# Ordering of the first pair's attention scores on TensorE against the eviction of the first value quad from PSUM

A Trainium2 kernel in raw Bass, reviewed for correctness before it was run.

## The reference

~~~python
import jax, jax.numpy as jnp
from jax import lax
import numpy as np
D_MODEL = 1024
BATCH = 1
SEQ = 512
DEPTH = 2
N_A = DEPTH // 2
N_B = DEPTH - N_A
N_HEADS = 16
HEAD_DIM = D_MODEL // N_HEADS
CONV_W = 3
D_FF = 2816
Q_BLOCK = 128
EPS = 1e-6
def rmsnorm(x, g):
    xf = x.astype(jnp.float32)
    y = xf * lax.rsqrt(jnp.mean(xf * xf, axis=-1, keepdims=True) + EPS)
    return (y * g).astype(x.dtype)
def causal_dwconv(u, w):
    width = w.shape[0]
    s = u.shape[1]
    up = jnp.pad(u, ((0, 0), (width - 1, 0), (0, 0)))
    return sum(up[:, i:i + s] * w[i] for i in range(width))
def short_conv_mixer(xn, w_in, conv_w, w_out):
    proj = xn @ w_in
    b, c, h = jnp.split(proj, 3, axis=-1)
    u = causal_dwconv(c * h, conv_w)
    return (b * u) @ w_out
def conv_ffn(xn, w_up, conv_w, w_down):
    up = xn @ w_up
    a, g = jnp.split(up, 2, axis=-1)
    a = causal_dwconv(a, conv_w)
    return (jax.nn.silu(a) * g) @ w_down
def forgetting_attention(q, k, v, c):
    bsz, nh, s_len, hd = q.shape
    nb = s_len // Q_BLOCK
    scale = hd ** -0.5
    qb = q.reshape(bsz, nh, nb, Q_BLOCK, hd).transpose(2, 0, 1, 3, 4)
    cb = c.reshape(bsz, nh, nb, Q_BLOCK).transpose(2, 0, 1, 3)
    kpos = jnp.arange(s_len)
    def one_block(args):
        q_i, c_i, i = args
        s = jnp.einsum('bhqd,bhkd->bhqk', q_i, k, preferred_element_type=jnp.float32) * scale
        s = s + c_i[..., None] - c[:, :, None, :]
        qpos = i * Q_BLOCK + jnp.arange(Q_BLOCK)
        s = jnp.where(kpos[None, :] <= qpos[:, None], s, -jnp.inf)
        p = jax.nn.softmax(s, axis=-1)
        return jnp.einsum('bhqk,bhkd->bhqd', p.astype(v.dtype), v)
    o = lax.map(one_block, (qb, cb, jnp.arange(nb)))
    return o.transpose(1, 0, 3, 2, 4).reshape(bsz, s_len, nh * hd)
def first_inputs(seed: int = 0) -> dict:
    key = jax.random.key(seed)
    ks = jax.random.split(key, 17)
    f32 = jnp.float32
    out_scale = (2 * DEPTH) ** -0.5
    def nrm(k, shape, scale):
        return jax.random.normal(k, shape, f32) * scale
    def gain(k, shape):
        return 1.0 + 0.02 * jax.random.normal(k, shape, f32)
    x = nrm(ks[0], (BATCH, SEQ, D_MODEL), 1.0)
    attn_norm = gain(ks[1], (DEPTH, D_MODEL))
    ffn_norm = gain(ks[2], (DEPTH, D_MODEL))
    a_w_in = nrm(ks[3], (N_A, D_MODEL, 3 * D_MODEL), D_MODEL ** -0.5)
    a_conv = nrm(ks[4], (N_A, CONV_W, D_MODEL), CONV_W ** -0.5)
    a_w_out = nrm(ks[5], (N_A, D_MODEL, D_MODEL), out_scale * D_MODEL ** -0.5)
    kv_norm = gain(ks[6], (D_MODEL,))
    w_kvf = jnp.concatenate([
        nrm(ks[7], (D_MODEL, 2 * D_MODEL), D_MODEL ** -0.5),
        nrm(ks[8], (D_MODEL, N_HEADS), 0.1 * D_MODEL ** -0.5),
    ], axis=1)
    b_f = jax.random.uniform(ks[9], (N_HEADS,), f32, 1.0, 6.0)
    k_norm = gain(ks[10], (HEAD_DIM,))
    b_w_qg = nrm(ks[11], (N_B, D_MODEL, 2 * D_MODEL), D_MODEL ** -0.5)
    q_norm = gain(ks[12], (N_B, HEAD_DIM))
    b_w_out = nrm(ks[13], (N_B, D_MODEL, D_MODEL), out_scale * D_MODEL ** -0.5)
    ffn_w_up = nrm(ks[14], (DEPTH, D_MODEL, 2 * D_FF), D_MODEL ** -0.5)
    ffn_conv = nrm(ks[15], (DEPTH, CONV_W, D_FF), CONV_W ** -0.5)
    ffn_w_down = nrm(ks[16], (DEPTH, D_FF, D_MODEL), out_scale * D_FF ** -0.5)
    return {"x": x, "attn_norm": attn_norm, "ffn_norm": ffn_norm,
            "a_w_in": a_w_in, "a_conv": a_conv, "a_w_out": a_w_out,
            "kv_norm": kv_norm, "w_kvf": w_kvf, "b_f": b_f, "k_norm": k_norm,
            "b_w_qg": b_w_qg, "q_norm": q_norm, "b_w_out": b_w_out,
            "ffn_w_up": ffn_w_up, "ffn_conv": ffn_conv, "ffn_w_down": ffn_w_down}
def first_block(x, attn_norm, ffn_norm, a_w_in, a_conv, a_w_out, kv_norm, w_kvf, b_f,
              k_norm, b_w_qg, q_norm, b_w_out, ffn_w_up, ffn_conv, ffn_w_down):
    bsz, s_len, d = x.shape
    k = v = c = None
    for l in range(DEPTH):
        if l < N_A:
            xn = rmsnorm(x, attn_norm[l])
            x = x + short_conv_mixer(xn, a_w_in[l], a_conv[l], a_w_out[l])
        else:
            if l == N_A:
                h = rmsnorm(x, kv_norm)
                kvf = h @ w_kvf
                k_s = kvf[..., :d].reshape(bsz, s_len, N_HEADS, HEAD_DIM)
                v_s = kvf[..., d:2 * d].reshape(bsz, s_len, N_HEADS, HEAD_DIM)
                f_logit = (kvf[..., 2 * d:] + b_f).astype(jnp.float32)
                k = rmsnorm(k_s, k_norm).transpose(0, 2, 1, 3)
                v = v_s.transpose(0, 2, 1, 3)
                c = jnp.cumsum(jax.nn.log_sigmoid(f_logit), axis=1).transpose(0, 2, 1)
            j = l - N_A
            xn = rmsnorm(x, attn_norm[l])
            qg = xn @ b_w_qg[j]
            q = rmsnorm(qg[..., :d].reshape(bsz, s_len, N_HEADS, HEAD_DIM), q_norm[j])
            q = q.transpose(0, 2, 1, 3)
            o = forgetting_attention(q, k, v, c)
            o = o * jax.nn.sigmoid(qg[..., d:])
            x = x + o @ b_w_out[j]
        xn = rmsnorm(x, ffn_norm[l])
        x = x + conv_ffn(xn, ffn_w_up[l], ffn_conv[l], ffn_w_down[l])
    return x
DEPTH_2 = 1
GLA_HEADS = 4
GLA_DK = D_MODEL // 2 // GLA_HEADS
GLA_DV = D_MODEL // GLA_HEADS
GLA_QK_W = GLA_HEADS * GLA_DK
GLA_V_W = GLA_HEADS * GLA_DV
GLA_GATE_RANK = 16
GLA_GATE_NORMALIZER = 16.0
GLA_LOG_GATE_MIN = -0.5
GLA_CHUNK = 64
SWA_HEADS = 8
SWA_KV_HEADS = 2
SWA_HEAD_DIM = 128
SWA_Q_W = SWA_HEADS * SWA_HEAD_DIM
SWA_KV_W = SWA_KV_HEADS * SWA_HEAD_DIM
SWA_WINDOW = 128
SWA_BLOCK = 128
ROPE_THETA = 10000.0
D_FF_2 = -(-8 * D_MODEL // (3 * 256)) * 256
NORM_EPS = 1e-6
IN_SPLITS = (GLA_QK_W, GLA_QK_W, GLA_V_W, GLA_V_W, GLA_GATE_RANK, GLA_GATE_RANK,
             SWA_Q_W, SWA_KV_W, SWA_KV_W, D_MODEL, D_MODEL)
D_IN = sum(IN_SPLITS)
def _rms_norm(x, g):
    xf = x.astype(jnp.float32)
    y = xf * lax.rsqrt(jnp.mean(xf * xf, axis=-1, keepdims=True) + NORM_EPS)
    return (y * g.astype(jnp.float32)).astype(x.dtype)
def _rope(x, pos):
    half = x.shape[-1] // 2
    inv_freq = ROPE_THETA ** (-jnp.arange(half, dtype=jnp.float32) / half)
    ang = pos.astype(jnp.float32)[:, None] * inv_freq[None, :]
    cos = jnp.cos(ang)[None, :, None, :]
    sin = jnp.sin(ang)[None, :, None, :]
    x1, x2 = x[..., :half], x[..., half:]
    return jnp.concatenate([x1 * cos - x2 * sin, x2 * cos + x1 * sin], axis=-1)
def _gla_direction(q, k, v, log_g, include_diag):
    bsz, nh, s, dk = q.shape
    dv = v.shape[-1]
    c = GLA_CHUNK
    n = s // c
    q = q.reshape(bsz, nh, n, c, dk)
    k = k.reshape(bsz, nh, n, c, dk)
    log_g = log_g.reshape(bsz, nh, n, c, dk)
    v = v.reshape(bsz, nh, n, c, dv)
    b = jnp.cumsum(log_g, axis=3)
    b_last = b[:, :, :, -1:, :]
    q_dec = q * jnp.exp(b)
    k_inv = k * jnp.exp(-b)
    k_tail = k * jnp.exp(b_last - b)
    mask = jnp.tril(jnp.ones((c, c), dtype=bool), k=0 if include_diag else -1)
    scores = jnp.where(mask, jnp.einsum("bhncd,bhnmd->bhncm", q_dec, k_inv), 0.0)
    o_intra = jnp.einsum("bhncm,bhnme->bhnce", scores, v)
    chunk_kv = jnp.einsum("bhnmd,bhnme->nbhde", k_tail, v)
    chunk_decay = jnp.exp(jnp.moveaxis(b_last[:, :, :, 0, :], 2, 0))
    def step(state, inp):
        kv_n, dec_n = inp
        return dec_n[..., None] * state + kv_n, state
    _, states = lax.scan(step, jnp.zeros((bsz, nh, dk, dv), q.dtype), (chunk_kv, chunk_decay))
    o_inter = jnp.einsum("bhncd,nbhde->bhnce", q_dec, states)
    return (o_intra + o_inter).reshape(bsz, nh, s, dv)
def _gla_branch(q, k, v, r, lr_f, lr_b, up_f, bias_f, up_b, bias_b, out_g):
    bsz, s, _ = q.shape
    f32 = jnp.float32
    def heads(t, d):
        return t.astype(f32).reshape(bsz, s, GLA_HEADS, d).transpose(0, 2, 1, 3)
    def log_gate(lr, up, bias):
        z = lr.astype(f32) @ up.astype(f32) + bias.astype(f32)
        lg = jnp.maximum(jax.nn.log_sigmoid(z) / GLA_GATE_NORMALIZER, GLA_LOG_GATE_MIN)
        return heads(lg, GLA_DK)
    qh = heads(q, GLA_DK) * (GLA_DK ** -0.5)
    kh = heads(k, GLA_DK)
    vh = heads(v, GLA_DV)
    o_fwd = _gla_direction(qh, kh, vh, log_gate(lr_f, up_f, bias_f), True)
    flip = lambda t: jnp.flip(t, axis=2)
    o_bwd = flip(_gla_direction(flip(qh), flip(kh), flip(vh),
                                flip(log_gate(lr_b, up_b, bias_b)), False))
    o = _rms_norm(o_fwd + o_bwd, out_g)
    o = o.transpose(0, 2, 1, 3).reshape(bsz, s, GLA_V_W)
    return (o * jax.nn.silu(r.astype(f32))).astype(q.dtype)
def _swa_branch(q, k, v, q_g, k_g, sinks):
    bsz, s, _ = q.shape
    f32 = jnp.float32
    hd, hkv, blk = SWA_HEAD_DIM, SWA_KV_HEADS, SWA_BLOCK
    grp = SWA_HEADS // SWA_KV_HEADS
    n = s // blk
    pos = jnp.arange(s)
    q = _rope(_rms_norm(q.astype(f32).reshape(bsz, s, SWA_HEADS, hd), q_g), pos)
    k = _rope(_rms_norm(k.astype(f32).reshape(bsz, s, hkv, hd), k_g), pos)
    v = v.astype(f32).reshape(bsz, s, hkv, hd)
    def context(t):
        tp = jnp.pad(t, ((0, 0), (blk, blk), (0, 0), (0, 0)))
        return jnp.concatenate(
            [tp[:, o * blk:o * blk + s].reshape(bsz, n, blk, hkv, hd) for o in range(3)], axis=2)
    kc, vc = context(k), context(v)
    qb = q.reshape(bsz, n, blk, hkv, grp, hd)
    scores = jnp.einsum("bnqhgd,bnkhd->bnhgqk", qb, kc) * (hd ** -0.5)
    q_off = jnp.arange(blk)
    k_off = jnp.arange(3 * blk) - blk
    in_window = jnp.abs(k_off[None, :] - q_off[:, None]) <= SWA_WINDOW
    k_abs = jnp.arange(n)[:, None] * blk + k_off[None, :]
    in_seq = (k_abs >= 0) & (k_abs < s)
    mask = in_window[None, :, :] & in_seq[:, None, :]
    scores = jnp.where(mask[None, :, None, None], scores, -jnp.inf)
    sink = sinks.astype(f32).reshape(1, 1, hkv, grp, 1, 1)
    m = jnp.maximum(scores.max(axis=-1, keepdims=True), sink)
    p = jnp.exp(scores - m)
    denom = p.sum(axis=-1, keepdims=True) + jnp.exp(sink - m)
    o = jnp.einsum("bnhgqk,bnkhd->bnqhgd", p / denom, vc)
    return o.reshape(bsz, s, SWA_Q_W)
def second_inputs(seed: int = 0) -> dict:
    key = jax.random.key(seed)
    ks = jax.random.split(key, 20)
    f32 = jnp.float32
    nrm = lambda k, shape, scale: jax.random.normal(k, shape, f32) * scale
    gain = lambda k, d: 1.0 + 0.02 * jax.random.normal(k, (DEPTH_2, d), f32)
    return {
        "x": nrm(ks[0], (BATCH, SEQ, D_MODEL), 1.0),
        "norm_mix_g": gain(ks[1], D_MODEL),
        "w_in": nrm(ks[2], (DEPTH_2, D_MODEL, D_IN), D_MODEL ** -0.5),
        "gla_gate_up_fwd": nrm(ks[3], (DEPTH_2, GLA_GATE_RANK, GLA_QK_W), GLA_GATE_RANK ** -0.5),
        "gla_gate_bias_fwd": nrm(ks[4], (DEPTH_2, GLA_QK_W), 0.02),
        "gla_gate_up_bwd": nrm(ks[5], (DEPTH_2, GLA_GATE_RANK, GLA_QK_W), GLA_GATE_RANK ** -0.5),
        "gla_gate_bias_bwd": nrm(ks[6], (DEPTH_2, GLA_QK_W), 0.02),
        "gla_out_norm_g": gain(ks[7], GLA_DV),
        "w_o_gla": nrm(ks[8], (DEPTH_2, GLA_V_W, D_MODEL), GLA_V_W ** -0.5),
        "swa_q_norm_g": gain(ks[9], SWA_HEAD_DIM),
        "swa_k_norm_g": gain(ks[10], SWA_HEAD_DIM),
        "swa_sinks": nrm(ks[11], (DEPTH_2, SWA_HEADS), 0.5),
        "w_o_swa": nrm(ks[12], (DEPTH_2, SWA_Q_W, D_MODEL), SWA_Q_W ** -0.5),
        "w_out": nrm(ks[13], (DEPTH_2, D_MODEL, D_MODEL), D_MODEL ** -0.5),
        "norm_ffn_g": gain(ks[14], D_MODEL),
        "w_ffn_in": nrm(ks[15], (DEPTH_2, D_MODEL, 2 * D_FF_2), D_MODEL ** -0.5),
        "w_ffn_out": nrm(ks[16], (DEPTH_2, D_FF_2, D_MODEL), D_FF_2 ** -0.5),
    }
def second_block(x, norm_mix_g, w_in, gla_gate_up_fwd, gla_gate_bias_fwd, gla_gate_up_bwd,
              gla_gate_bias_bwd, gla_out_norm_g, w_o_gla, swa_q_norm_g, swa_k_norm_g,
              swa_sinks, w_o_swa, w_out, norm_ffn_g, w_ffn_in, w_ffn_out):
    split_at = tuple(int(i) for i in np.cumsum(IN_SPLITS)[:-1])
    for l in range(DEPTH_2):
        h = _rms_norm(x, norm_mix_g[l])
        proj = h @ w_in[l]
        (g_q, g_k, g_v, g_r, g_lr_f, g_lr_b,
         s_q, s_k, s_v, gate_a, gate_b) = jnp.split(proj, split_at, axis=-1)
        y_gla = _gla_branch(g_q, g_k, g_v, g_r, g_lr_f, g_lr_b,
                            gla_gate_up_fwd[l], gla_gate_bias_fwd[l],
                            gla_gate_up_bwd[l], gla_gate_bias_bwd[l],
                            gla_out_norm_g[l]) @ w_o_gla[l]
        y_swa = _swa_branch(s_q, s_k, s_v, swa_q_norm_g[l], swa_k_norm_g[l],
                            swa_sinks[l]).astype(x.dtype) @ w_o_swa[l]
        merged = jax.nn.sigmoid(gate_a) * y_gla + jax.nn.sigmoid(gate_b) * y_swa
        x = x + merged @ w_out[l]
        h2 = _rms_norm(x, norm_ffn_g[l])
        gu = h2 @ w_ffn_in[l]
        ff_gate, ff_up = gu[..., :D_FF_2], gu[..., D_FF_2:]
        x = x + (jax.nn.silu(ff_gate) * ff_up) @ w_ffn_out[l]
    return x
def setup_inputs(seed=0):
    out = dict(first_inputs(seed))
    for name, value in second_inputs(seed + 1).items():
        if name != "x":
            out[name + "_2"] = value
    return out
def reference(
    x, attn_norm, ffn_norm, a_w_in, a_conv, a_w_out, kv_norm, w_kvf, b_f, k_norm, b_w_qg,
    q_norm, b_w_out, ffn_w_up, ffn_conv, ffn_w_down, norm_mix_g_2, w_in_2, gla_gate_up_fwd_2,
    gla_gate_bias_fwd_2, gla_gate_up_bwd_2, gla_gate_bias_bwd_2, gla_out_norm_g_2, w_o_gla_2,
    swa_q_norm_g_2, swa_k_norm_g_2, swa_sinks_2, w_o_swa_2, w_out_2, norm_ffn_g_2, w_ffn_in_2,
    w_ffn_out_2,
):
    x = first_block(
        x, attn_norm, ffn_norm, a_w_in, a_conv, a_w_out, kv_norm, w_kvf, b_f, k_norm, b_w_qg,
        q_norm, b_w_out, ffn_w_up, ffn_conv, ffn_w_down,
    )
    return second_block(
        x, norm_mix_g_2, w_in_2, gla_gate_up_fwd_2, gla_gate_bias_fwd_2, gla_gate_up_bwd_2,
        gla_gate_bias_bwd_2, gla_out_norm_g_2, w_o_gla_2, swa_q_norm_g_2, swa_k_norm_g_2,
        swa_sinks_2, w_o_swa_2, w_out_2, norm_ffn_g_2, w_ffn_in_2, w_ffn_out_2,
    )
_drawn_inputs = setup_inputs
def setup_inputs(seed=0):
    import zlib
    import numpy as np
    out = dict(_drawn_inputs(seed))
    spreads = {}
    factors = {'attn_norm': 2.751,
     'ffn_norm': 4.208,
     'kv_norm': 8.0,
     'k_norm': 8.0,
     'q_norm': 8.0,
     'norm_mix_g_2': 4.615,
     'gla_gate_bias_fwd_2': 8.0,
     'gla_gate_up_bwd_2': 2.685,
     'gla_gate_bias_bwd_2': 64.0,
     'gla_out_norm_g_2': 27.096,
     'swa_q_norm_g_2': 23.423,
     'swa_k_norm_g_2': 23.124,
     'swa_sinks_2': 8.0,
     'norm_ffn_g_2': 16.435}
    for name, (base, spread) in spreads.items():
        noise = np.random.default_rng([zlib.crc32(name.encode()), seed]).standard_normal(out[name].shape)
        drawn = base * np.exp(spread * noise) if base else spread * noise
        out[name] = __import__('jax').numpy.asarray(drawn.astype(out[name].dtype))
    for name, factor in factors.items():
        out[name] = (out[name] * factor).astype(out[name].dtype)
    return out
~~~

## The kernel before

This version failed with a data race:

~~~text
PsumBankConflict: PSUM bank conflict (core 0): PE WRITE(PS) and the earlier Activation READ(PS) both use PSUM bank 3, partitions 0-31, and nothing orders them: the earlier instruction is Activation instruction #149 and engine PE is only synchronized with Activation instructions through #147. Two engines may not access one 2048-byte PSUM bank within the same 32-partition quadrant at the same time, reads included and whether or not their bytes overlap (here partitions 0-127 on Activation and 0-127 on PE): the bank is one single-ported RAM per partition and the hardware does not arbitrate. On trn2 the NEFF runs to completion and NRT reports TRAINIUM_NC_ERROR_TYPE_PSUM_COLLISION (NRT_EXEC_COMPLETED_WITH_ERR, code 1004), a colliding read can return corrupted data and a colliding Activation or DVE write is mostly dropped; measured for every pairing of a PE write, an Activation read or write and a DVE read or write in one block, clean across quadrants and across banks. Order the two with a semaphore wait, or put them on different banks. (neuron-cc's scheduler fences such pairs, in a pass concourse does not run; Tile serializes the accesses to each PSUM bank.)
Prior Instruction I-10652 : ACT Activation out=[dt.float32@VF0_101_set+256:[[1024, 128], [1, 256]]] in=[dt.float32@PS_set+1792:[[4096, 128], [1, 256]], 0, dt.float32@TINY_51_set+1:[[80, 128], [1, 1]], 0] func=ActivationFunctionType.Copy  update:S[v_ready]++1
[cut]
~~~

Parts that the change does not touch are left out, as marked.

~~~python
from contextlib import ExitStack
import numpy as np
import concourse.bass as bass
from concourse import mybir
F32 = mybir.dt.float32
F32R = mybir.dt.float32r
BF16 = mybir.dt.bfloat16
ACT = mybir.ActivationFunctionType
ALU = mybir.AluOpType
AX = mybir.AxisListType
P = 128
S = 512
D = 1024
KT = D // P
TB = S // P
FF = 2816
FT = FF // P
EPS = 1e-6
NEG = -1e30
HEADS = 16
HD = D // HEADS
PAIRS = HEADS // 2
GH = 4
GDK = 128
CH = P
NCH = S // CH
GATE_RANK = 16
NC = 2 * GATE_RANK
GATE_FLOOR = -float(np.log(np.expm1(8.0)))
SWA_GROUPS = 2
SWA_Q = 4
G_Q, G_K, G_V, G_R, G_LR = 0, 512, 1024, 2048, 3072
S_Q, S_K, S_V, GA, GB = 3104, 4128, 4384, 4640, 5664
(R_ATTN, R_FFN, R_KV, R_MIX, R_FFN2, R_ACONV, R_GBF, R_GBB, R_OUTG, R_SQG, R_SKG, R_QN, R_KN,
 R_BF) = (0, 16, 32, 40, 48, 56, 80, 84, 88, 90, 91, 92, 93, 94)
N_PRM = 96
N_FC = 3 * FT
N_IDLE = 12
C_ID, C_ONE, C_ONE64, C_CAUSAL, C_UPPER, C_GF, C_GB, C_COS = 0, 128, 256, 384, 512, 640, 768, 896
C_SIN = C_COS + S
N_CONST = C_SIN + S
# ... lines 42 to 103 left out
def build(nc, T, out):
    with ExitStack() as ctx:
        sems = {}
        def sem(name):
            if name not in sems:
                sems[name] = ctx.enter_context(nc.semaphore(name))
            return sems[name]
        LINE = 512
# ... lines 112 to 118 left out
        IDF = at("IDF", [P, P], F32)
        ONE = at("ONE", [P, P], F32)
        TINY = at("TINY", [P, 80], F32)
        MASKW = at("MASKW", [P, 3 * P], BF16)
        MUPPER, MCAUSAL = MASKW[:, 0:P], MASKW[:, 2 * P:3 * P]
        PRM = at("PRM", [P, N_PRM], F32)
        FC = at("FC", [P, 2 * N_FC], F32)
        SINK = TINY[:, 72:80]
        COL = at("COL", [P, 40], F32)
        EPSC, ONEC, TICK = COL[:, 0:1], COL[:, 1:2], COL[:, 2:3]
        NEGM, RS, RINV = COL[:, 4:12], COL[:, 12:20], COL[:, 20:28]
        SNEG, SRS, SINV, SESK = [COL[:, c:c + 4] for c in (4, 8, 12, 16)]
        RT3, EPS_R3, SPLUS, SINKN = TINY[:, 40:44], TINY[:, 44:48], TINY[:, 60:64], TINY[:, 64:72]
        SVAR, SHR, SHRR = [TINY[:, c:c + 4].rearrange("p (t h) -> p t h", t=2) for c in (48, 52, 56)]
        pos[0] = (pos[0] + LINE - 1) // LINE * LINE
        XT = at("XT", [P, KT, S], F32)
        ROWS = at("ROWS", [P, TB, D], F32, pos[0])
        XH = at("XH", [P, KT, S], F32R)
        XL = at("XL", [P, KT, S], F32R)
# ... lines 138 to 142 left out
        RING = at("RING", [P, 4, 2, KT, P], F32R)
        WH, WL = [RING[:, s, 0] for s in range(4)], [RING[:, s, 1] for s in range(4)]
        W_at = [None] * 10
        W = [None] * 10
# ... lines 147 to 149 left out
        BIG = pos[0]
        KB = 1024
# ... lines 152 to 156 left out
        XIN = at("XIN", [P, TB, D], F32, BIG)
        PROW = at("PROW", [P, 3, P], F32, BIG + 16 * KB)
        CST = at("CST", [P, C_GF], F32, BIG + 18 * KB)
        SQX = at("SQX", [P, TB, D], F32, BIG + 64 * KB)
        GROW = at("GROW", [2 * KT, P], F32, W_at[9])
        DIAG = at("DIAG", [P, S], F32, W_at[3])
        IDLE = at("IDLE", [P, P], F32, W_at[7])
        XSS, XR, XRR = [TINY[:, c:c + TB] for c in (48, 52, 56)]
        BUH = at("BUH", [P, KT, S], F32R, BIG + 32 * KB)
        BUL = at("BUL", [P, KT, S], F32R, BIG + 48 * KB)
        HH = at("HH", [P, FT, S], F32R, BIG)
        HL = at("HL", [P, FT, S], F32R, BIG + 44 * KB)
        X2H = at("X2H", [P, KT, S], F32R, BIG)
        X2L = at("X2L", [P, KT, S], F32R, BIG + 16 * KB)
        OH = at("OH", [P, KT, S], F32R, BIG)
        OL = at("OL", [P, KT, S], F32R, BIG + 16 * KB)
        OF = at("OF", [P, KT, S], F32, BIG + 32 * KB)
        HSQ = at("HSQ", [P, S], F32, BIG + 48 * KB)
        HSQH = at("HSQH", [P, S], F32R, BIG + 50 * KB)
        HSQL = at("HSQL", [P, S], F32R, BIG + 52 * KB)
        EPSF = at("EPSF", [P, S], F32, BIG + 54 * KB)
        ONE64 = at("ONE64", [P, P], F32R, BIG + 84 * KB)
        HRRF = at("HRRF", [P, S], F32, BIG + 86 * KB)
        KQF = [[at(f"{n}{b}", [P, S], F32, BIG + (56 + 4 * k + 2 * b) * KB) for b in range(2)]
               for k, n in enumerate(("KF", "QF"))]
        VF = [at(f"VF{b}", [P, TB, 2 * P], F32, BIG + (64 + 4 * b) * KB) for b in range(2)]
        PROB = [[at(f"PROB{h}{q}", [P, (q + 1) * P], F32, BIG + (72 + 5 * h) * KB + (0, 512, 1536, 3072)[q])
                 for q in range(TB)] for h in range(2)]
        PT = [[at(f"PT{h}{j}", [P, (TB - j) * P], F32, (W_at[3 + 3 * h], W_at[4 + 3 * h], W_at[5] + 1024 * h,
# ... lines 186 to 189 left out
        SGT = [at(f"SGT{k}", [P, S], F32, BIG + (82 + 2 * k) * KB) for k in range(2)]
        HVF, HRF = W[1][:, 0:S], W[2][:, 0:S]
        NAR = at("NAR", [P, KT, NC], F32, W_at[7])
        FOLD = at("FOLD", [P, P], F32, W_at[7] + KB)
        CUM = [W[8][:, 0:S], W[9][:, 0:S]]
        RT, EPS_R = TINY[:, 0:TB], TINY[:, TB:2 * TB]
        SOFT = [(h, q) for q in (3, 2, 1, 0) for h in range(2)]
        NS = len(SOFT)
# ... lines 198 to 201 left out
        YGH = at("YGH", [P, KT, S], F32R, BIG)
        YGL = at("YGL", [P, KT, S], F32R, BIG + 16 * KB)
        YSH = at("YSH", [P, KT, S], F32R, BIG + 32 * KB)
        YSL = at("YSL", [P, KT, S], F32R, BIG + 48 * KB)
        MGH = at("MGH", [P, KT, S], F32R, BIG)
        MGL = at("MGL", [P, KT, S], F32R, BIG + 16 * KB)
        BC = at("BC", [P, 2 * GH, S], F32, BIG + 32 * KB)
        RG = [at(f"RG{k}", [P, TB, 2 * P], F32, BIG + (64, 48)[k] * KB) for k in range(2)]
        VG = [at(f"VG{k}", [P, TB, 2 * P], F32, BIG + (68, 52)[k] * KB) for k in range(2)]
        QS = [at(f"QS{k}", [P, S], F32, BIG + (72, 56)[k] * KB) for k in range(2)]
        KS = [at(f"KS{k}", [P, S], F32, BIG + (74, 58)[k] * KB) for k in range(2)]
        ON = at("ON", [P, TB, 2 * P], F32, BIG + 60 * KB)
        SD = [at(f"SD{d}", [P, NCH - 1, 2 * P], F32, BIG + (76 + 3 * d) * KB) for d in range(2)]
        SC = at("SC", [P, S], F32, BIG + 83 * KB)
        KTF = at("KTF", [P, S], F32, BIG + 85 * KB)
        QD = [at(f"QD{d}", [P, S], F32, W_at[3 + d]) for d in range(2)]
        KI = [at(f"KI{d}", [P, S], F32, W_at[5 + d]) for d in range(2)]
        KTT = [at(f"KTT{d}", [P, S], F32, W_at[7 + d]) for d in range(2)]
        SCT = at("SCT", [P, S], F32, W_at[1])
        SQ = [at(f"SQ{b}", [P, 2 * P], F32, W_at[1 + b // 2] + b % 2 * KB) for b in range(TB)]
        GSS, GR, GRR = COL[:, 4:8], COL[:, 8:12], COL[:, 12:16]
        GMASK = [W[9][:, 0:P], W[9][:, P:2 * P]]
        EBL = [W[9][:, 2 * P + d * NCH:2 * P + (d + 1) * NCH] for d in range(2)]
        UP = at("UP", [P, 2 * GH * GDK], F32, BIG + 60 * KB)
        LRT = at("LRT", [P, S], F32, W_at[8])
        LOW = [slice(2 * GATE_RANK * g, 2 * GATE_RANK * (g + 1)) for g in range(4)]
        ZC = [at(f"ZC{k}", [P, S], F32, BIG + 2 * k * KB) for k in range(2 * GH)]
        SP = [at(f"SP{k}", [P, S], F32, BIG + (16 + 2 * k) * KB) for k in range(6)]
        RESET = at("RESET", [P, S], F32, BIG + 28 * KB)
        Z_BANK = (2, 3, 6, 7, 4, 5, 6, 7)
        ZT = [0, GH, 1, GH + 1, 2, GH + 2, 3, GH + 3]
        SGA = [at(f"SGA{m}", [P, S], F32, BIG + (64 + 2 * m) * KB if m < 5 else W_at[m - 2]) for m in range(KT)]
        XN = at("XN", [P, TB, 2 * P], F32, BIG + 40 * KB)
        SROT = at("SROT", [P, S], F32, BIG + 44 * KB)
        SSQ = at("SSQ", [P, S], F32, BIG + 46 * KB)
        COS = at("COS", [P, S], F32, BIG + 56 * KB)
        SIN = at("SIN", [P, S], F32, BIG + 58 * KB)
        KR = [at(f"KR{g}", [P, S], F32, BIG + (74 + 2 * g) * KB) for g in range(SWA_GROUPS)]
        QR = [at(f"QR{h}", [P, S], F32, BIG + (60 + 2 * h) * KB if h < 2 else W_at[1 + h]) for h in range(8)]
        VS = [at(f"VS{k}", [P, 2, 2 * P], F32, W_at[1 + k]) for k in range(2)]
        SPROB = [at(f"SPROB{t}", [P, 3 * P], F32, BIG + 78 * KB + 1536 * t) for t in range(SWA_Q)]
        SPT = [at(f"SPT{k}", [P, S], F32, (BIG + 84 * KB, BIG + 86 * KB, W_at[9])[k]) for k in range(3)]
        GT = [W[6], W[7]]
        X_BANK = (4, 0, 6, 0, 0, 0)
        OUT_TILES = ((0, 4), (4, 7), (7, 8))
        WIN = [list(range(max(0, q - 1), min(TB - 1, q + 1) + 1)) for q in range(TB)]
        SEEN = [sum(len(w) for w in WIN[:q]) for q in range(TB + 1)]
        PT_ACT = [sum(len(WIN[k % TB]) - 1 for k in range(n)) for n in range(2 * TB + 1)]
        def x_place(m, half):
            return 4 * half + m // 4 * 2 + m % 2, m // 2 % 2 * 2 * P
        X_ORDER = (0, 2, 1, 3, 4, 6, 5, 7)
# ... lines 253 to 258 left out
        PS = ctx.enter_context(nc.psum_tensor("PS", [P, 8, S], F32))
        cums = nc.dram_tensor("cums", (HEADS, S), F32, kind="Internal").ap()
# ... lines 261 to 286 left out
        G_FIRST = [0, 1, 2, 3]
        G_LAST = [6, 7, 4, 5]
        ph["gate"] = wphase(4, 1, [(qg, 0, KT, lambda i, m=m: D + m * P) for m in G_FIRST])
        HEAD_UNITS = [("k", 0), ("q", 0), ("v", 0), ("v", 1), ("k", 1)]
# ... lines 291 to 301 left out
        ph["up1"], ph["down1"] = ffn_phases(1)
        def columns(w, *starts):
            return [(w, 0, KT, lambda i, c=c: c) for c in starts]
        ph["gla"] = wphase(4, 1, [u for i in range(GH) for u in columns(
            w_in, G_Q + i * P, G_K + i * P, G_V + 2 * i * P, G_V + (2 * i + 1) * P, G_R + 2 * i * P, G_R + (2 * i + 1) * P)])
        ph["ga"] = wphase(4, 1, columns(w_in, *[GA + m * P for m in range(5)]))
        SWA_DOUBLES = (S_K, S_Q, S_Q + 2 * P, S_V, S_Q + 4 * P, S_Q + 6 * P)
        ph["swa"] = wphase(4, 1, columns(w_in, *[c + u * P for c in SWA_DOUBLES for u in range(2)]), first=2)
        M1 = [("og", 0), ("og", 1), ("og", 2), ("og", 3), ("og", 4), ("ga", 5), ("ga", 6), ("og", 5), ("gb", 0), ("og", 6),
              ("ga", 7), ("og", 7)]
        ph["merge1"] = wphase(4, 1, [u for name, m in M1 for u in (
            columns(w_og, m * P) if name == "og" else columns(w_in, (GA if name == "ga" else GB) + m * P))])
        ph["merge2"] = wphase(4, 1, [u for m in range(KT) for u in columns(w_in, GB + m * P) + columns(w_os, m * P)][1:])
        ph["out2"] = wphase(4, 2, square_units(w_out))
        ph["up2"], ph["down2"] = ffn_phases(2)
        loaded = [sem(f"weights_loaded{s}") for s in range(4)]
        high_done, split_done, unit_done = sem("weights_high"), sem("weights_split"), sem("unit_done")
        def tile(t, m):
            return t[:, m, :] if isinstance(m, int) else t[:, bass.ds(m, 1), :].rearrange("p a n -> p (a n)")
        def window_out(t, i, q):
            c = slice(q * P, (q + 1) * P)
            return t[:, i * SWA_Q:(i + 1) * SWA_Q, c] if isinstance(i, int) else t[:, bass.ds(i * SWA_Q, SWA_Q), c]
        def column(t, m):
            return t[:, m:m + 1] if isinstance(m, int) else t[:, bass.ds(m, 1)]
        ORDER = {0: 0, 1: 1, 2: 2, 3: 3, 4: 4, 5: 5}
        def tiles(n):
            return ORDER[n] * KT
        def scaled(n):
            return tiles(n) + 2 * KT
        block = ctx.enter_context(nc.Block())
        @block.sync
        def _(sp):
            def load_x():
                for t in range(TB):
                    sp.dma_start(XIN[:, t, :], T["x"][0, t * P:(t + 1) * P, :]).then_inc(sem(f"x_loaded{t}"), 16)
            def load_parameters():
                sp.wait_ge(sem("zeroed"), 2)
                for to, src in PARAM_DMAS(PROW, T):
                    sp.dma_start(to, src).then_inc(sem("params"), 16)
                sp.dma_start(SINK[:, :], T["swa_sinks_2"][0].partition_broadcast(P)).then_inc(sem("params"), 16)
                sp.dma_start(CST[:, C_CAUSAL:C_UPPER + P], T["consts"][:, C_CAUSAL:C_UPPER + P]).then_inc(sem("params"), 16)
            def load_narrow(w, c):
                sp.dma_start(NAR[:, :, :], w[:, :, c:c + NC]).then_inc(sem("narrow_loaded"), 16)
            def load_up():
                sp.wait_ge(sem("zeroed"), 3)
                for g in range(4):
                    for d, name in enumerate(("gla_gate_up_fwd_2", "gla_gate_up_bwd_2")):
                        low = LOW[g].start + d * GATE_RANK
                        sp.dma_start(UP[low:low + GATE_RANK, d * GH * GDK:(d + 1) * GH * GDK],
                                     T[name][0]).then_inc(sem("up_loaded"), 16)
            for name, p in ph.items():
                if name == "up0":
                    load_narrow(kvf, 2 * D + HEADS - NC)
                if name == "up1":
                    sp.wait_ge(unit_done, ph["attn_out"].unit(0, 1))
                    load_narrow(w_in, G_LR)
                    sp.dma_start(W[9][:, 0:2 * P], T["consts"][:, C_GF:C_GF + 2 * P]).then_inc(sem("tables"), 16)
                def body(i, p=p):
                    for j, (w, k0, nk, c) in enumerate(p.units):
                        if p is ph["gla"] and j == 4:
                            load_up()
                        free = p.before(i, j)
                        if free is not None:
                            sp.wait_ge(split_done, free)
                            if not isinstance(i, int):
                                sp.sem_inc(sem("sync_step"), 1)
                        sp.dma_start(RAW[p.slot(j)][:, 0:nk, :], w[:, k0:k0 + nk, bass.ds(c(i), P)]).then_inc(
                            loaded[p.slot(j)], 16)
                        if p is ph["mix"] and isinstance(i, int) and i == 0:
                            if j == 0:
                                load_x()
                            elif j == 2:
                                load_parameters()
                loop(sp, p.iters, body)
            for part in range(2):
                c = slice(OUT_TILES[part][0] * P, OUT_TILES[part][1] * P)
                for t in range(TB):
                    sp.wait_ge(sem("out_rows"), part * TB + t + 1)
                    sp.dma_start(out[0, t * P:(t + 1) * P, c], ROWS[:, t, c]).then_inc(sem("stored"), 16)
            sp.wait_ge(sem("last_rows"), 1)
            c = slice(OUT_TILES[2][0] * P, D)
            sp.dma_start(out[0].rearrange("(t p) d -> p t d", p=P)[:, :, c], ROWS[:, :, c]).then_inc(sem("stored"), 16)
            sp.wait_ge(sem("stored"), 16 * (2 * TB + 1))
        @block.gpsimd
        def _(pool):
            pool.wait_ge(sem("zeroed"), 2)
            for p in ph.values():
                def body(i, p=p):
                    for j, (w, k0, nk, c) in enumerate(p.units):
                        s = p.slot(j)
                        free = p.before(i, j)
                        if free is not None:
                            pool.wait_ge(unit_done, free)
                        pool.wait_ge(loaded[s], p.load_count(i, j) * 16)
                        if not isinstance(i, int):
                            pool.tensor_tensor(TICK, ONEC, ONEC, ALU.mult)
                        for h, (k0_, k1) in enumerate(((0, 4), (4, nk))):
                            hi = pool.tensor_scalar(WH[s][:, k0_:k1, :], RAW[s][:, k0_:k1, :], 1.0, 1.0, ALU.mult, ALU.mult)
                            hi.then_inc(high_done, 1)
                            pool.wait_ge(high_done, p.unit(i, j) * 2 + (h + 1))
                            lo = pool.tensor_tensor(WL[s][:, k0_:k1, :], RAW[s][:, k0_:k1, :],
                                                    WH[s][:, k0_:k1, :].bitcast(F32), ALU.subtract)
                            if h:
                                lo.then_inc(split_done, 1)
                loop(pool, p.iters, body)
        @block.tensor
        def _(pe):
            def unit(p, i, j, bank, xh, xl, first=True, last=True, ready=None):
                pe.wait_ge(split_done, p.unit(i, j) + 1)
                s, (_, k0, nk, _) = p.slot(j), p.units[j]
                for k in range(nk):
                    if ready:
                        pe.wait_ge(ready[0], ready[2] + ready[1] * (k0 + k + 1))
                    o = PS[:, bank, :]
                    pe.matmul(o, WH[s][:, k, :], xh[:, k0 + k, :], start=first and k == 0, stop=False)
                    pe.matmul(o, WH[s][:, k, :], xl[:, k0 + k, :], start=False, stop=False)
                    mm = pe.matmul(o, WL[s][:, k, :], xh[:, k0 + k, :], start=False, stop=last and k == nk - 1)
                mm.then_inc(unit_done, 1)
            def product(o, ah, al, bh, bl, start=True, stop=True, loose=False):
                pe.matmul(o, ah, bh, start=start, stop=False, skip_group_check=loose)
                pe.matmul(o, ah, bl, start=False, stop=False, skip_group_check=loose)
                return pe.matmul(o, al, bh, start=False, stop=stop, skip_group_check=loose)
            def row_sums(n):
                pe.wait_ge(sem("acc"), tiles(n) + KT)
                pe.matmul(PS[:, 7, :], ONE[:, :], W[1][:, 0:S], start=True, stop=True).then_inc(sem("nsum"), 1)
            def residual(p, n, groups, xh, xl, ready, banks_read):
                tpi = p.U // groups
                def body(i):
                    for t in range(tpi):
                        m = i * tpi + t
                        if t >= 2 or not isinstance(i, int) or i > 0:
                            pe.wait_ge(sem("resid"), tiles(n) + m - 1)
                        else:
                            pe.wait_ge(*banks_read[t])
                        for g in range(groups):
                            unit(p, i, t * groups + g, t % 2, xh, xl, g == 0, g == groups - 1,
                                 ready if isinstance(i, int) and i == 0 and t == 0 else None)
                loop(pe, p.iters, body)
            def turn_rows(n, part):
                first, last = OUT_TILES[part]
                pe.wait_ge(sem("resid"), tiles(n) + last)
                for t in range(TB):
                    if part == 1:
                        pe.wait_ge(sem("out_rows"), t + 1)
                    for m in range(first, last):
                        bank, c = (2 + t, (m - first) * P) if part < 2 else (6, t * P)
                        tr = pe.transpose(PS[:, bank, c:c + P], XT[:, m, t * P:(t + 1) * P], IDF[:, :])
                    tr.then_inc(sem("out_t"), 1)
            def last_products(p, l, n):
                for m in range(KT):
                    i, t = divmod(m, 2)
                    if m >= 2:
                        pe.wait_ge(sem("resid"), tiles(n) + m - 1)
                    else:
                        pe.wait_ge(sem(("ffn_a", "ffn_g")[t]), (l + 1) * FT)
                    for g in range(3):
                        unit(p, i, 3 * t + g, t, HH, HL, g == 0, g == 2, (sem("ffn_low"), 1, l * FT) if m == 0 else None)
                        if m == 4 and g == 0:
                            turn_rows(n, 0)
                        if m == 7 and g == 0:
                            turn_rows(n, 1)
                turn_rows(n, 2)
            def ffn(l, n):
                pu, pd = ph[f"up{l}"], ph[f"down{l}"]
                def body(i):
                    for q in range(2):
                        m = 2 * i + q
                        for k in range(2):
                            if not isinstance(i, int) or i > 0:
                                pe.wait_ge(sem(f"ffn_{'ag'[k]}"), m + (l * FT - 1))
                            elif q == 0:
                                pe.wait_ge(sem("resid"), tiles(n) + KT - 1 + k)
                            unit(pu, i, 2 * q + k, 2 * q + k, XH, XL,
                                 ready=(sem("xld"), 1, scaled(n)) if isinstance(i, int) and i == 0 and q == k == 0 else None)
                            if isinstance(i, int) and i == 0 and q == k == 0:
                                row_sums(n)
                loop(pe, pu.iters, body)
                if l == 2:
                    last_products(pd, l, n + 1)
                    return
                residual(pd, n + 1, 3, HH, HL, (sem("ffn_low"), 1, l * FT),
                         [(sem("ffn_a"), (l + 1) * FT), (sem("ffn_g"), (l + 1) * FT)])
            def scores(p):
                pe.wait_ge(sem("k_feature"), p + 1)
                pe.wait_ge(sem("q_feature"), p + 1)
                if p > 0:
                    pe.wait_ge(sem("pt_a"), 3 * p)
                    pe.wait_ge(sem("pt_b"), 3 * p)
                    pe.wait_ge(sem("pt_2"), p)
                kf, qf = KQF[0][p % 2], KQF[1][p % 2]
                def product_of(h, q):
                    n, r = (q + 1) * P, slice(HD * h, HD * h + HD)
                    bank, c = score_place(h, q)
                    return pe.matmul(PS[:, bank, c:c + n], qf[r, q * P:n], kf[r, 0:n], start=True, stop=True,
                                     skip_group_check=True)
                product_of(0, 3).then_inc(sem("scores_a3"), 1)
                product_of(1, 3).then_inc(sem("scores_b3"), 1)
                product_of(0, 1).then_inc(sem("scores_a1"), 1)
                product_of(1, 2)
                product_of(0, 2)
                pe.wait_ge(sem("scores_a1"), p + 1)
                product_of(1, 1)
                if p == 0:
                    pe.wait_ge(sem("v_ready"), 2)
                product_of(0, 0).then_inc(sem("scores_rest"), 1)
                product_of(1, 0).then_inc(sem("scores_rest"), 1)
            def turn(p):
                for h in range(2):
                    pe.wait_ge(sem("prob"), (2 * p + h + 1) * TB)
                    for j in (0, 1, 3, 2):
                        bank, c = prob_place(h, j)
                        for q in range(j, TB):
                            tr = pe.transpose(PS[:, bank, c + (q - j) * P:c + (q - j + 1) * P],
                                              PROB[h][q][:, j * P:(j + 1) * P], IDF[:, :])
                        tr.then_inc(sem("prob_t"), 1)
            def weigh(p):
                pe.wait_ge(sem("v_ready"), 2 * (p // 2 + 1))
                if p == 0:
                    pe.wait_ge(sem("g_evicted"), 3)
                else:
                    pe.wait_ge(sem("o_read"), p)
                v = VF[p // 2 % 2]
                pe.wait_ge(sem("pt_a"), 3 * (p + 1))
                pe.wait_ge(sem("pt_b"), 3 * (p + 1))
                pe.wait_ge(sem("pt_2"), p + 1)
                for j in range(TB):
                    for h in range(2):
                        c = (p % 2 * 2 + h) * HD
                        pe.matmul(PS[HD * h:HD * h + HD, 2, j * P:S], v[:, j, c:c + HD], PT[h][j][:, :], start=j == 0,
                                  stop=j == TB - 1, skip_group_check=True).then_inc(sem("weighed"), 1)
            def head_half(n, half):
                p, bank = ph["quads"], n % 2
                j = head_unit("kq"[bank], n // 2)
                s = p.slot(j)
                if half == 0:
                    pe.wait_ge(split_done, p.unit(0, j) + 1)
                    if n < 2:
                        pe.wait_ge(sem("g_evicted"), n + 1)
                    elif n % 4 == 0 or n < 4:
                        pe.wait_ge(sem("var"), n - 1)
                    else:
                        pe.wait_ge(sem("v_ready"), n // 4 * 2 + (1 if n % 4 == 2 else 2))
                xh, xl = (X2H, X2L) if bank == 0 else (XH, XL)
                for k in range(4 * half, 4 * half + 4):
                    o = PS[:, bank, :]
                    pe.matmul(o, WH[s][:, k, :], xh[:, k, :], start=k == 0, stop=False)
                    pe.matmul(o, WH[s][:, k, :], xl[:, k, :], start=False, stop=False)
                    mm = pe.matmul(o, WL[s][:, k, :], xh[:, k, :], start=False, stop=k == KT - 1)
                if half:
                    mm.then_inc(unit_done, 1)
            def head_sums(n):
                pe.wait_ge(sem("sq_split"), 2 * n + 2)
                pe.matmul(PS[:, n % 2, :], ONE64[:, :], HSQH[:, :], start=True, stop=False)
                pe.matmul(PS[:, n % 2, :], ONE64[:, :], HSQL[:, :], start=False, stop=True).then_inc(sem("sq_sum"), 1)
            def value_piece(quad, t):
                p = ph["quads"]
                j = head_unit("v", 2 * quad)
                s = p.slot(j)
                bank, half = (3 if quad == 0 else 0) + t // 2, t % 2
                if t == 0:
                    pe.wait_ge(split_done, p.unit(0, j + 1) + 1)
                if half == 0:
                    if quad > 0:
                        pe.wait_ge(sem("var"), 4 * quad + 1 + bank)
                    elif t == 0:
                        pe.wait_ge(sem("g_evicted"), 4)
                o = PS[:, bank, half * 2 * P:(half + 1) * 2 * P].rearrange("p (a n) -> p a n", a=2)
                for k in range(KT):
                    c = slice(t * P, (t + 1) * P)
                    pe.matmul(o, X2H[:, k, c], RING[:, s:s + 2, 0, k, :], start=k == 0, stop=False)
                    pe.matmul(o, X2H[:, k, c], RING[:, s:s + 2, 1, k, :], start=False, stop=False)
                    mm = pe.matmul(o, X2L[:, k, c], RING[:, s:s + 2, 0, k, :], start=False, stop=k == KT - 1)
                if t == TB - 1:
                    mm.then_inc(unit_done, 2)
                elif half:
                    mm.then_inc(sem("half_done"), 1)
            def gate_half(n, half):
                p, bank = ph["late"], n % 2
                s = p.slot(n)
                if half == 0:
                    pe.wait_ge(split_done, p.unit(0, n) + 1)
                    if n < 2:
                        pe.wait_ge(sem("var"), 15 + n)
                    else:
                        pe.wait_ge(sem("g_evicted"), 4 + n - 1)
                for k in range(4 * half, 4 * half + 4):
                    o = PS[:, bank, :]
                    pe.matmul(o, WH[s][:, k, :], XH[:, k, :], start=k == 0, stop=False)
                    pe.matmul(o, WH[s][:, k, :], XL[:, k, :], start=False, stop=False)
                    mm = pe.matmul(o, WL[s][:, k, :], XH[:, k, :], start=False, stop=k == KT - 1)
                if half:
                    mm.then_inc(unit_done, 1)
            def narrow_products(n, ready):
                pe.wait_ge(sem("narrow"), ready)
                for k in range(KT):
                    pe.wait_ge(sem("resid"), tiles(n) + k + 1)
                    r = k % 4 * NC
                    mm = pe.matmul(PS[r:r + NC, 4, :], NAR[:, k, :], XT[:, k, :], start=k < 4, stop=k >= 4,
                                   skip_group_check=True)
                    if k >= 4:
                        mm.then_inc(sem("narrow_sum"), 1)
            def fold(partial, ready):
                pe.wait_ge(sem("narrow"), ready)
                pe.matmul(PS[:, 6, :], FOLD[:, :], partial, start=True, stop=True).then_inc(sem("narrow_sum"), 1)
            def attention():
                p = ph["gate"]
                narrow_products(1, 1)
                unit(p, 0, 0, 0, XH, XL, ready=(sem("xld"), 1, scaled(1)))
                row_sums(1)
                unit(p, 0, 1, 1, XH, XL)
                unit(p, 0, 2, 2, XH, XL)
                fold(W[1][:, 0:S], 2)
                pe.wait_ge(sem("narrow"), 2)
                for t in range(TB):
                    tr = pe.transpose(PS[:, 5, t * P:(t + 1) * P], W[0][:, t * P:(t + 1) * P], IDF[:, :])
                tr.then_inc(sem("scale_t"), 1)
                unit(p, 0, 3, 3, XH, XL)
                pe.wait_ge(sem("x2_low"), KT)
                for n in range(2):
                    head_half(n, 0)
                    head_half(n, 1)
                head_sums(0)
                value_piece(0, 0)
                head_sums(1)
                for t in range(1, TB):
                    value_piece(0, t)
                head_half(2, 0)
                head_half(2, 1)
                for p in range(PAIRS):
                    k_next, q_next = 2 * p + 2, 2 * p + 3
                    scores(p)
                    if p % 2 == 1 and p < PAIRS - 1:
                        head_sums(k_next)
                    if p > 0:
                        weigh(p - 1)
                    if p == PAIRS - 1:
                        gate_half(1, 1)
                        gate_half(2, 0)
                        gate_half(2, 1)
                        turn(p)
                        gate_half(3, 0)
                        gate_half(3, 1)
                    elif p % 2 == 0:
                        head_sums(k_next)
                        head_half(q_next, 0)
                        head_half(q_next, 1)
                        if p < PAIRS - 2:
                            head_half(k_next + 2, 0)
                            head_half(k_next + 2, 1)
                            head_sums(q_next)
                            turn(p)
                            head_half(q_next + 2, 0)
                            head_half(q_next + 2, 1)
                        else:
                            gate_half(0, 0)
                            gate_half(0, 1)
                            head_sums(q_next)
                            turn(p)
                            gate_half(1, 0)
                    else:
                        quad = p // 2 + 1
                        value_piece(quad, 0)
                        head_sums(q_next)
                        for t in range(1, TB):
                            value_piece(quad, t)
                        turn(p)
                        head_half(k_next + 2, 0)
                        head_half(k_next + 2, 1)
                weigh(PAIRS - 1)
                residual(ph["attn_out"], 2, 1, OH, OL, (sem("o_low"), 1, 0),
                         [(sem("g_evicted"), 7), (sem("g_evicted"), 8)])
            def half_unit(p, j, half, bank, xh, xl, free=None, ready=None):
                s, o = p.slot(j), PS[:, bank, :]
                if half == 0:
                    pe.wait_ge(split_done, p.unit(0, j) + 1)
                    if free:
                        pe.wait_ge(*free)
                for k in range(4 * half, 4 * half + 4):
                    if ready is not None:
                        pe.wait_ge(sem("xld"), ready + k + 1)
                    pe.matmul(o, WH[s][:, k, :], xh[:, k, :], start=k == 0, stop=False)
                    pe.matmul(o, WH[s][:, k, :], xl[:, k, :], start=False, stop=False)
                    mm = pe.matmul(o, WL[s][:, k, :], xh[:, k, :], start=False, stop=k == KT - 1)
                if half:
                    mm.then_inc(unit_done, 1)
            def token_block(p, j, t, half_sem, free, bank=0):
                s = p.slot(j)
                if t == 0:
                    pe.wait_ge(split_done, p.unit(0, j + 1) + 1)
# ... lines 691 to 1027 left out
        def _(act):
# ... lines 1029 to 1080 left out
            def values(quad, c):
# ... lines 1082 to 1087 left out
                for t in range(2):
                    cp = act.activation(VF[quad % 2][:, 2 * c + t, :], PS[:, (3 if quad == 0 else 0) + c,
                                                                         t * 2 * P:(t + 1) * 2 * P], ACT.Copy,
                                        scale=RT[:, 2 * c + t:2 * c + t + 1])
                cp.then_inc(sem("v_ready"), 1)
            def exps(p, first, last):
                for k in range(first, last):
# ... lines 1095 to 2063 left out
N_PARAM_DMAS = 2 + 8 + 4 + 1 + 2
# ... lines 2065 to 2082 left out
def kernel(**inputs):
# ... lines 2084 to 2087 left out
    for name, a in {**inputs, "consts": constants()}.items():
        a = np.ascontiguousarray(a)
        arrays[f"in_{name}"] = a
        T[name] = nc.dram_tensor(f"in_{name}", a.shape, F32, kind="ExternalInput").ap()
    out = nc.dram_tensor("out", (1, S, D), F32, kind="ExternalOutput").ap()
# ... lines 2093 to 2096 left out
~~~

## The change

The score matmuls of head pair 0 reuse PSUM banks that first hold the value projections of quad 0, which ScalarE copies out in `values(0, c)`. The change makes `scores(0)` wait until both copies are counted in `v_ready` before it issues any product. Later pairs keep their waits on `pt_a`, `pt_b` and `pt_2`, which cover the transposed probabilities of the pair before. The mid-sequence wait ahead of `product_of(0, 0)` is then redundant and is removed.

~~~diff
--- before.py
+++ after.py
@@ -483,9 +483,11 @@
                          [(sem("ffn_a"), (l + 1) * FT), (sem("ffn_g"), (l + 1) * FT)])
             def scores(p):
                 pe.wait_ge(sem("k_feature"), p + 1)
                 pe.wait_ge(sem("q_feature"), p + 1)
-                if p > 0:
+                if p == 0:
+                    pe.wait_ge(sem("v_ready"), 2)
+                else:
                     pe.wait_ge(sem("pt_a"), 3 * p)
                     pe.wait_ge(sem("pt_b"), 3 * p)
                     pe.wait_ge(sem("pt_2"), p)
                 kf, qf = KQF[0][p % 2], KQF[1][p % 2]
@@ -500,10 +502,8 @@
                 product_of(1, 2)
                 product_of(0, 2)
                 pe.wait_ge(sem("scores_a1"), p + 1)
                 product_of(1, 1)
-                if p == 0:
-                    pe.wait_ge(sem("v_ready"), 2)
                 product_of(0, 0).then_inc(sem("scores_rest"), 1)
                 product_of(1, 0).then_inc(sem("scores_rest"), 1)
             def turn(p):
                 for h in range(2):
~~~

## The check

The check is the build for the chip, then a run in the instruction-level simulator with its race detector on. The run must end, and the outputs must be finite and agree with the reference within bounds. The ways it can end:

A. it passes
B. a data race: two accesses to the same memory (SBUF, PSUM or DRAM) that nothing orders, a PSUM bank conflict among them
C. a semaphore race: a wait that different increments can meet, or an increment or clear that is not ordered with a wait and can change what the wait sees
D. deadlock or hang: instructions wait on each other for ever, whether the build finds the cycle, the simulator stops, or the run times out
E. NaN or inf turns up in an output or on the way
F. wrong values: finite, but they differ from the reference by more than the check allows
G. a read of memory that was never written or still holds another tile's data, or an access out of bounds
H. the build refuses the kernel: no space, an operand or instruction that the hardware rules do not allow, or a check of the builder such as low-precision accumulation
I. the chip stops the program with an error

## The review, before the run

**The reported conflict.** The Activation read is at `PS+1792`. With 512 columns per bank this is bank 3, second half. The output `VF0+256` is token block 1, so the instruction is the second copy of `values(0, 0)`, the one that raises `v_ready` to 1. The Trainium skill's PSUM page says two engines may not use one bank and quadrant at once, reads included, so this copy must finish before TensorE writes bank 3.

**Which products touch banks 3 and 4.** `score_place` is not shown, but sizes bound it. The old code issued six products before its wait: 512, 512, 256, 384, 384 and 256 columns, 2304 in all. At most the two 256s can share a bank, so they need five banks. Banks 0 and 1 carry head units and sums, and bank 2 is the output of `weigh`. That leaves 3 to 7, so the early products hit both value banks. The old wait stood too late for both value banks, not for one.

**New order.** `if p == 0: pe.wait_ge(sem("v_ready"), 2)` now precedes all eight products. Each `values` call does two copies and one `then_inc(sem("v_ready"), 1)` on the last, so 2 means banks 3 and 4 have both been read, given in-order ScalarE. Safe.

**Is `v_ready` unambiguous?** The shown increments come from ScalarE alone. The third needs `value_piece(1, …)`, issued by TensorE after `scores(1)`, so the count cannot pass 2 early. `weigh(0)` also asks for 2. Safe.

**Pairs 1 to 7.** The `else` branch keeps `3 * p`, `3 * p` and `p`. No wait is lost for p > 0. For p = 0, `product_of(0, 0)` and `product_of(1, 0)` still follow the `v_ready` wait in program order.

**Row-tile ordering.** Heads 0 and 1 use rows 0-63 and 64-127. The self-wait on `scores_a1` before `product_of(1, 1)` is untouched.

**Deadlock.** This is the real new risk, because TensorE now stops before `scores_a3`. The inputs for `values(0, 1)` come from `value_piece(0, 2)` and `value_piece(0, 3)`, the last of which does `mm.then_inc(unit_done, 2)`. Both are issued before `head_half(2, …)` and `scores(0)`. `scale_t`, from which the row scales appear to follow, is earlier still.

A cycle needs ScalarE to run an exponential of pair 0, or work behind `head_sums(2)`, before `values(0, 1)`. The message gives evidence on part of this. TensorE is ordered through #147, and #148 and #149 fit the two copies. So no pair-0 exponential stands before `values(0, 0)`, since TensorE could not yet be ordered behind one. Work behind `head_sums(2)` before the second copy would already have blocked the old version at its later wait. Only a pair-0 exponential between the two `values(0, c)` calls would be a new cycle, and that part of the ScalarE program is left out.

**Other engines during the longer stall.** GpSimd waits on `unit_done` to free ring slots and SyncE waits on `split_done`. The shown `values(0, 1)` inputs need no further weight unit. VectorE should need `scores_a3` only for pair 0's softmax.

**Banks 5, 6 and 7 at p = 0.** They held the scale transposes, the fold and the row sums. The new wait is earlier and stronger than the old one, so it can only add ordering. Their readers are in omitted code.

**Buffers, shapes, numerics.** `KQF`, `VF`, `PROB`, the operands and their slices are unchanged. No arithmetic changes, and no new read of unwritten memory appears. The diff adds no instruction form the build could refuse.

**Least trust.** The ScalarE order around `values(0, 0)`, `values(0, 1)` and the first `exps(0, …)`. Next is the chance of a second, independent fault hidden behind the first conflict, since the earlier run stopped there.

Chances: A 0.78, B 0.09, C 0.01, D 0.07, E 0.01, F 0.02, G 0.01, H 0.01, I 0.00.

Forecast: A

## The result

The version deadlocked.

~~~text
DeadlockException: Deadlock detected!
simulate(): machine quiescent with 40 timeline(s) still parked — deadlock:
  core 0 I-10729: parked on SemWait { wait: SyncWait { sync_type: semaphore, id: 106, ant_name: Some("unit_done"), wait_mode: sem_ge_imm, wait_value: Some(112), wait_reg: None }, receive_overhead_ns: 4 }
  core 0 I-12657: parked on SemWait { wait: SyncWait { sync_type: semaphore, id: 149, ant_name: Some("scores_a3"), wait_mode: sem_ge_imm, wait_value: Some(2), wait_reg: None }, receive_overhead_ns: 11 }
  core 0 I-1531: parked on SemWait { wait: SyncWait { sync_type: semaphore, id: 106, ant_name: Some("unit_done"), wait_mode: sem_ge_imm, wait_value: Some(112), wait_reg: None }, receive_overhead_ns: 8 }
  core 0 I-4425: parked on DeviceAcquire { device: Engine { engine: PE, component: WAIT_STAGE }, role: OTHER, parts: DeviceParts { mask: 65535, mode: 0 } }
  core 0 I-4425: parked on SemWait { wait: SyncWait { sync_type: semaphore, id: 148, ant_name: Some("v_ready"), wait_mode: sem_ge_imm, wait_value: Some(4), wait_reg: None }, receive_overhead_ns: 29 }
  core 0 I-4426: parked on DeviceAcquire { device: Engine { engine: PE, component: WAIT_STAGE }, role: OTHER, parts: DeviceParts { mask: 65535, mode: 0 } }
  core 0 I-4427: parked on DeviceAcquire { device: Engine { engine: PE, component: WAIT_STAGE }, role: OTHER, parts: DeviceParts { mask: 65535, mode: 0 } }
  core 0 I-4428: parked on DeviceAcquire { device: Engine { engine: PE, component: WAIT_STAGE }, role: OTHER, parts: DeviceParts { mask: 65535, mode: 0 } }
  core 0 I-4429: parked on DeviceAcquire { device: Engine { engine: PE, component: WAIT_STAGE }, role: OTHER, parts: DeviceParts { mask: 65535, mode: 0 } }
  core 0 I-4430: parked on DeviceAcquire { device: Engine { engine: PE, component: WAIT_STAGE }, role: OTHER, parts: DeviceParts { mask: 65535, mode: 0 } }
  core 0 I-4431: parked on DeviceAcquire { device: Engine { engine: PE, component: WAIT_STAGE }, role: OTHER, parts: DeviceParts { mask: 65535, mode: 0 } }
  core 0 I-4432: parked on DeviceAcquire { device: Engine { engine: PE, component: WAIT_STAGE }, role: OTHER, parts: DeviceParts { mask: 65535, mode: 0 } }
  core 0 I-4438: parked on DeviceAcquire { device
~~~

## The repair

A later version passed the same check. Against the failing version:

~~~diff
--- before.py
+++ after.py
@@ -531,22 +531,22 @@
                                   stop=j == TB - 1, skip_group_check=True).then_inc(sem("weighed"), 1)
             def head_half(n, half):
                 p, bank = ph["quads"], n % 2
                 j = head_unit("kq"[bank], n // 2)
                 s = p.slot(j)
                 if half == 0:
                     pe.wait_ge(split_done, p.unit(0, j) + 1)
                     if n < 2:
                         pe.wait_ge(sem("g_evicted"), n + 1)
-                    elif n % 4 == 0 or n < 4:
+                    elif n < 4 or n % 4 < 2:
                         pe.wait_ge(sem("var"), n - 1)
                     else:
-                        pe.wait_ge(sem("v_ready"), n // 4 * 2 + (1 if n % 4 == 2 else 2))
+                        pe.wait_ge(sem("v_ready"), (n + 1) // 2)
                 xh, xl = (X2H, X2L) if bank == 0 else (XH, XL)
                 for k in range(4 * half, 4 * half + 4):
                     o = PS[:, bank, :]
                     pe.matmul(o, WH[s][:, k, :], xh[:, k, :], start=k == 0, stop=False)
                     pe.matmul(o, WH[s][:, k, :], xl[:, k, :], start=False, stop=False)
                     mm = pe.matmul(o, WL[s][:, k, :], xh[:, k, :], start=False, stop=k == KT - 1)
                 if half:
                     mm.then_inc(unit_done, 1)
             def head_sums(n):
~~~

## Why

The hang comes from `head_half`, which the change does not touch. Its wait on the PSUM bank reads:

`elif n % 4 == 0 or n < 4:` then `pe.wait_ge(sem("var"), n - 1)`, otherwise `pe.wait_ge(sem("v_ready"), n // 4 * 2 + (1 if n % 4 == 2 else 2))`.

For n = 5, n % 4 is 1 and n is not below 4, so the last branch runs and asks for `v_ready` ≥ 1 · 2 + 2 = 4.

**TensorE program order in `attention`.**
- Before the loop come heads 0 and 1, value quad 0 and head 2.
- Trip p = 0 has `k_next` = 2 and `q_next` = 3. It issues `scores(0)`, `head_sums(2)`, head 3, head 4, `head_sums(3)`, `turn(0)` and then `head_half(5, 0)`.
- Trip p = 1 issues `scores(1)`, `head_sums(4)`, `weigh(0)`, then `value_piece(1, 0)` to `value_piece(1, 3)`.

**The cycle.** The waiter, `head_half(5, 0)`, stands first in TensorE's order. The holder, `value_piece(1, …)`, stands later in the same order. `values` raises `v_ready` once per call, so quad 0 brings it to 2. Counts 3 and 4 need quad 1's products, which TensorE cannot issue while it waits.

There is a second knot. `value_piece(1, 2)` goes to bank 1 and waits for `var` ≥ 4 + 1 + 1 = 6, which by the pattern of these counts is the release of head 5 itself.

**The message.** It shows I-4425 parked on `v_ready` with `wait_value: Some(4)`, among PE wait-stage entries. In program order `head_half(5, 0)` is the first TensorE wait for that value. The wait for `scores_a3` ≥ 2 is a follower, since `scores(1)` stands behind the stuck wait. Counting from the gate phase, 4 gate units, heads 0 and 1, two value units and heads 2 to 4 make 11 increments of `unit_done`, and head 5 would be the twelfth. A wait for 112 fits if the earlier phases total 100. That total is an inference.

**The change.** It did its own job. TensorE passed `v_ready` ≥ 2 and ran on to head 5 with no bank conflict reported. The earlier version had the same `head_half` and the same call order, so by the code it would have hung there too. The conflict stopped it first.

**The repair.** The line `elif n < 4 or n % 4 < 2:` cures the fault. Head 5 now waits for `var` ≥ 4. Among the placements shown, the previous user of its bank 1 is head 3, and `head_sums(3)` stands earlier in TensorE's order. By the pattern of the counts `var` ≥ 4 is the release of head 3, so this is the right hazard, and the repaired version passed with the race detector on. Heads 9 and 13 had the same flaw: they asked for 6 and 8 before quads 2 and 3 were issued.

The new `(n + 1) // 2` has no part in the cure. The remaining cases n = 6, 7, 10, 11, 14 and 15 get 3, 4, 5, 6, 7 and 8 from both formulas.

The evidence does not settle the lines that raise `var`, nor which engines hold I-10729 and I-1531.

## On a chip

It would also hang on a chip, because TensorE waits for a count that only its own later matmuls can bring about. This rests on the code's order and on the Trainium skill's page on debugging hangs, which lists unsatisfiable semaphore waits as a cause of kernel hangs. No chip run is shown.

## The review in hindsight

The step that stopped short is the one on `v_ready`; its count is right, but its check of the waits is incomplete: "The third needs `value_piece(1, …)`, issued by TensorE after `scores(1)`, so the count cannot pass 2 early. `weigh(0)` also asks for 2. Safe." It held the decisive fact, that nothing beyond 2 can arrive before trip p = 1. It then checked that fact only against the waits in `scores` and `weigh`.

It assumed without checking that no other wait on `v_ready` asks for more during trip p = 0. `head_half` was printed in full. Putting the trip's arguments 3, 4 and 5 into its condition gives `var` ≥ 2, `var` ≥ 3 and `v_ready` ≥ 4. The last cannot be met in that trip.

The deadlock paragraphs looked only for cycles that the moved wait could create, and D was given 0.07. The review did name "a second, independent fault hidden behind the first conflict", but did not walk the TensorE program past `scores(0)` to look for one.

## What to carry to other kernels

When an earlier run stopped at its first race, that run did not test the code behind that point, so trace it as if it were new. For a semaphore near the change, list every wait on it, put in each trip's arguments, and check that the increments needed do not depend on work issued later on the waiting engine. A wait that guards a reused PSUM bank should cover at least the last earlier user of that bank, its reads included. Branches on n % 4 deserve all four residues written out.
